# A change to a kernel

A Trainium2 kernel in raw Bass. Each change is traced through the code before it is run; then its result is given, and at the end why.

## The inputs

From the reference program:

~~~python
D_MODEL = 1024
BATCH = 1
SEQ = 256
DEPTH = 2
GRID_W = 64
Q_BLOCK = 128
HEAD_DIM = 64
ROPE_THETA = 10000.0
EPS = 1e-6
NEG_INF = -1e30
A_HEADS = 8
A_KV_HEADS = 2
B_HEADS = 8
B_BRANCHES = ((128, 1), (512, 4), (2048, 16))
NUM_BUCKETS = 32
REL_MAX_DISTANCE = 1024
C_HEADS = 16
C_Q_RANK = 256
C_KV_RANK = 128
C_NOPE_DIM = 64
C_ROPE_DIM = 32
C_V_DIM = 64
D_FF = 4 * D_MODEL
A_Q_W = A_HEADS * HEAD_DIM
A_KV_W = A_KV_HEADS * HEAD_DIM
B_W = B_HEADS * HEAD_DIM
AB_IN_W = A_Q_W + 2 * A_KV_W + 3 * B_W
AB_OUT_IN = A_Q_W + B_W
C_DOWN_W = C_Q_RANK + C_KV_RANK + C_ROPE_DIM
C_QK_DIM = C_NOPE_DIM + C_ROPE_DIM
C_OUT_IN = C_HEADS * C_V_DIM
N_EVEN = (DEPTH + 1) // 2
N_ODD = DEPTH // 2
N_MIXERS = 4
RMS_EPS = 1e-6
D_FF_2 = ((8 * D_MODEL // 3 + 255) // 256) * 256
DA_HEAD_DIM = 64
DA_HEADS = D_MODEL // (2 * DA_HEAD_DIM)
DA_QBLOCK = 128
RT_HEADS = 4
RT_KEY_DIM = D_MODEL // RT_HEADS
RT_VAL_DIM = 2 * RT_KEY_DIM
RT_CHUNK = 128
SG_WIDTH = 3 * D_MODEL
SG_GROUPS = 8
def setup_inputs(seed=0):
    out = dict(first_inputs(seed))
    for name, value in second_inputs(seed + 1).items():
        if name != "x":
            out[name + "_2"] = value
    return out
def setup_inputs(seed=0):
    import zlib
    import numpy as np
    out = dict(_drawn_inputs(seed))
    spreads = {}
    factors = {'norm_mix_g': 4.603,
     'a_q_norm_g': 8.0,
     'a_k_norm_g': 8.0,
     'c_q_norm_g': 8.0,
     'c_kv_norm_g': 4.633,
     'ffn1_norm_2': 3.913,
     'ffn2_norm_2': 5.488,
     'da_q_gain_2': 7.313,
     'da_k_gain_2': 7.709,
     'da_subln_2': 10.739,
     'rt_subln_2': 58.045}
    for name, (base, spread) in spreads.items():
        noise = np.random.default_rng([zlib.crc32(name.encode()), seed]).standard_normal(out[name].shape)
        drawn = base * np.exp(spread * noise) if base else spread * noise
        out[name] = __import__('jax').numpy.asarray(drawn.astype(out[name].dtype))
    for name, factor in factors.items():
        out[name] = (out[name] * factor).astype(out[name].dtype)
    return out
~~~

## The kernel

This version passes the check below. Parts that the changes do not touch are left out, as marked.

~~~python
from contextlib import ExitStack
import math
import numpy as np
import concourse.bass as bass
from concourse import mybir
F32 = mybir.dt.float32
F32R = mybir.dt.float32r
BF16 = mybir.dt.bfloat16
ALU = mybir.AluOpType
ACT = mybir.ActivationFunctionType
AX_X = mybir.AxisListType.X
P = 128
T = 256
TB = T // P
D = 1024
KC = D // P
SLAB = 2048
IN_W = SLAB // KC
OUT_K = SLAB // D
RAW = 6
SPLIT = 3
EPS = 1e-6
WARM = 9
FINAL_Q = 4
HD = 64
A_HEADS, B_HEADS, C_HEADS, DA_HEADS, RT_HEADS = 8, 8, 16, 8, 4
C_NOPE, C_ROPE, C_RANK = 64, 32, 256
C_QK = C_NOPE + C_ROPE
# ... lines 29 to 44 left out
FIRST = {}
# ... lines 46 to 80 left out
C_ID, C_ONES, C_BLK, C_ROTA, C_ROTC, C_FLIP = (k * P for k in range(6))
C_HOT = 6 * P
C_CNT = C_HOT + REL
# ... lines 84 to 89 stand in the diff
    return static if i is None else i * step + static
def program(nc, weights, x, gains, columns, consts, rel_bias, lam, rope_gain, scratch, out):
    with ExitStack() as ctx:
        def sb(name, shape, dt=F32):
            return ctx.enter_context(nc.sbuf_tensor(name, shape, dt))
# ... lines 95 to 97 left out
        whi = sb("whi", [P, SPLIT, SLAB], F32R)
        wlo = sb("wlo", [P, SPLIT, SLAB], F32R)
        h = sb("h", [P, TB, D])
        xn = sb("xn", [P, TB * D])
        xhl = sb("xhl", [P, KC, 2, T], F32R)
        xh, xl = xhl[:, :, 0, :], xhl[:, :, 1, :]
        hid = sb("hid", [P, 3, 2 * T])
        hidh = sb("hidh", [P, 3, 2, T], F32R)
# ... lines 106 to 112 stand in the diff
        first_cols, ident = first_in[:, 0:KC], first_in[:, KC:KC + P]
        zero = sb("zero", [P, 512], BF16)
# ... lines 115 to 122 left out
        rstd8 = sb("rstd8", [P, 2, 8])
# ... lines 124 to 128 left out
        rstd = sb("rstd", [P, TB])
        mx = sb("mx", [P, 4, TB])
        nmx = sb("nmx", [P, 4, TB])
        den = sb("den", [P, 4, TB])
# ... lines 133 to 139 stand in the diff
        up = [ups[:, k, :] for k in range(4)]
        accs = ctx.enter_context(nc.psum_tensor("accs", [P, 4, 512], F32))
# ... lines 142 to 144 left out
        slab_used = sem("slab_used")
# ... lines 146 to 148 left out
        tabs_loaded = sem("tabs_loaded")
# ... lines 150 to 164 left out
        def S(name):
            if name not in SEMS:
                SEMS[name] = sem(name)
            return SEMS[name]
        def W(part, n, k, lo, hi, width=IN_W):
            return part[:, n % SPLIT, k * width + lo:k * width + hi]
        def first_high(act, part):
            half = slice(part * SLAB // 2, (part + 1) * SLAB // 2)
# ... lines 173 to 176 left out
            nc.scalar.copy(whi[:, 0, half], raw[:, 0, half]).then_inc(S("first_half") if part == 0 else hi_ready, 1)
        def first_low(dve, part):
            half = slice(part * SLAB // 2, (part + 1) * SLAB // 2)
# ... lines 180 to 185 left out
        def split_high(act, m, i=None):
            act.wait_ge(raw_loaded[m % RAW], after(16 * (m // RAW + 1), i, 16))
            if m >= SPLIT:
                act.wait_ge(slab_used, after(m - SPLIT + 1, i, RAW))
            nc.scalar.copy(whi[:, m % SPLIT, :], raw[:, m % RAW, :]).then_inc(hi_ready, 1)
        def split_low(dve, m, i=None):
            dve.wait_ge(hi_ready, after(m + 1, i, RAW))
            nc.vector.tensor_tensor(wlo[:, m % SPLIT, :], raw[:, m % RAW, :],
                                    whi[:, m % SPLIT, :].bitcast(F32),
                                    ALU.subtract).then_inc(lo_ready, 1)
        def three(out_ap, sh, sl, mh, ml, first, last):
            nc.tensor.matmul(out_ap, sh, mh, start=first, stop=False)
            nc.tensor.matmul(out_ap, sh, ml, start=False, stop=False)
            return nc.tensor.matmul(out_ap, sl, mh, start=False, stop=last)
        def project_features(n, bank, blocks=(0, 1)):
# ... lines 201 to 216 left out
        def project_wide(n, banks, blocks=(0, 1)):
            for j in blocks:
                bank = banks[j]
# ... lines 220 to 227 left out
        def project_tokens(n, bank, lo=0, hi=IN_W, blocks=range(TB)):
# ... lines 229 to 235 left out
        def project_out(n, fh, fl, first=False, last=False, blocks=range(TB), halves=range(2),
                        rows=range(OUT_K)):
# ... lines 238 to 270 left out
        def first_tokens(pe, n, q, bank):
            def part(t, first, low):
                for k in range(first, first + 4):
                    dst = bank[:, t * T:(t + 1) * T]
# ... lines 275 to 436 left out
        def bring_table(function):
            slot = int(function == ACT.Exp)
            nc.scalar.activation(table_sb[:, slot:slot + 1], eps[:, :], function)
# ... lines 440 to 592 left out
        def spread(dst, column):
            heads = column.shape[1]
# ... lines 595 to 601 left out
        sub_o = sb("sub_o", [P, 2 * T])[:, :]
# ... lines 603 to 651 left out
        def feed_tensor(pe, name, kind, s, i, per):
# ... lines 653 to 661 left out
            else:
                pe.wait_ge(S("feed_hidden_low"), after(FED[name] + g + 1, i, per))
                project_out(n, lambda k: hidh[:, g % per, k, :], lambda k: hidl[:, g % per, k, :],
                            first=g == 0 and i is None).then_inc(slab_used, 1)
# ... lines 666 to 744 left out
        def area(chunk, n):
            return big[:, chunk * T:(chunk + n) * T].rearrange("p (c n) -> p c n", n=T)
        qa, ka, qb, kb_ = area(0, 4), area(4, 1), area(5, 4), area(9, 4)
        va = big[:, 13 * T:14 * T].rearrange("p (t n) -> p t n", t=TB)
        vb = big[:, 14 * T:18 * T].rearrange("p (t n) -> p t n", t=TB)
# ... lines 750 to 758 stand in the diff
        HEADS = A_HEADS + B_HEADS
        AB_PAIRS = HEADS // 2
        A_PAIRS = A_HEADS // 2
        rope_rows = tabs[:, T:2 * T]
# ... lines 763 to 782 left out
        def head_bank(u):
            return up[u % 2]
# ... lines 785 to 791 left out
        def ab_tensor(pe):
# ... lines 793 to 848 left out
            def turn(u):
# ... lines 850 to 925 left out
        def ab_scalar(act):
# ... lines 927 to 934 left out
            def root(i):
                act.wait_ge(S("ab_sums"), i + 1)
                act.wait_ge(S("scale_ready"), SCALES.index("ab_eps") + 1)
                g = GROUPS[KINDS[i]]
                for t in range(TB):
                    ins = nc.scalar.activation(std8[:, i % 2, g * t:g * t + g], sums8[:, i % 2, g * t:g * t + g],
                                               ACT.Sqrt, bias=eps_ab[:, t:t + 1], scale=1.0 / HD)
                ins.then_inc(S("ab_std"), 1)
# ... lines 943 to 946 left out
            def v_copy(s, dst, lo):
                act.wait_ge(slab_used, n_ab + s + 1)
                act.wait_ge(rstd_ready, ROOTS[0] + 1)
                for t in range(TB):
                    ins = nc.scalar.activation(dst[:, t, :], ab_bank(s)[:, t * T + lo:(t + 1) * T], ACT.Copy,
                                               scale=rstd[:, t:t + 1])
                ins.then_inc(S("ab_v"), 1)
# ... lines 954 to 1010 left out
        def ab_vector(dve):
# ... lines 1012 to 1030 left out
            def roped(i):
# ... lines 1032 to 1035 left out
                unit, cross, dst = (by_head(tok_view(tile, kind)) for tile in (unit_tok, cross_tok, roped_tok))
# ... lines 1037 to 1040 left out
                cos, sin = (rope_tab[:, at + k, :, :].unsqueeze(2).broadcast_to([P, TB, g, HD]) for k in range(2))
# ... lines 1042 to 1049 left out
            def plain(i):
                s = (3, 4, 6, 7)[i]
                at = 2 * (i >= 2)
                dst = (qb, kb_)[i % 2][:, at:at + 2, :]
# ... lines 1054 to 1108 left out
            for c in range(1, 8):
                front(2 * c)
                front(2 * c + 1)
                if c == 1:
                    dve.wait_ge(S("rope_ready"), 7)
                    nc.vector.tensor_tensor(roped_tok, roped_tok, cross_tok, ALU.add).then_inc(S("ab_roped"), 1)
# ... lines 1115 to 1127 left out
        def table_vector(dve):
            dve.wait_ge(S("rel_table"), 1)
            nc.vector.scalar_tensor_tensor(tab_sb[:, :], up[3][:, :], 8.0, cnt_sb[:, :],
                                           ALU.mult, ALU.add).then_inc(S("rel_sum"), 1)
# ... lines 1132 to 1136 left out
        n_c = FIRST["c_in"]
        n_co = FIRST["c_out"]
        C_BASE = A_HEADS + B_HEADS
        cqh, cql, ckh, ckl = hidh[:, 0, :, :], hidl[:, 0, :, :], hidh[:, 1, 0, :], hidl[:, 1, 0, :]
# ... lines 1141 to 1148 stand in the diff
            def down_turn(dst, tok):
                for c in range(2):
                    for t in range(TB):
# ... lines 1152 to 1165 stand in the diff
                for m in range(2):
                    j = 2 * w + m
                    mm = three(bank[:, m * T:(m + 1) * T], whi[:, n % SPLIT, j * P:(j + 1) * P],
                               wlo[:, n % SPLIT, j * P:(j + 1) * P], ckh, ckl, True, True)
                return mm
            def vals(t, hf, bank):
                n = n_c + 3
# ... lines 1173 to 1194 stand in the diff
                for kb in range(TB):
                    for b in range(TB):
                        mm = nc.tensor.transpose(turn_bank[:, kb * T + b * P:kb * T + (b + 1) * P],
                                                 prob4[:, u % 4, b * T + kb * P:b * T + (kb + 1) * P], ident)
                mm.then_inc(S("att_turned"), 1)
# ... lines 1200 to 1205 stand in the diff
                        mm = nc.tensor.matmul(value_bank[half(m), 0:T], vc[:, kb, 64 * u:64 * u + 64],
                                              hid[:, m, kb * T:(kb + 1) * T], start=kb == 0, stop=kb == TB - 1)
                        if kb == TB - 1:
                            mm.then_inc(S("att_o"), 1)
            def out_piece(s, t, half_):
                return project_out(n_co + s, *features(2 * s), first=s == 0, blocks=(t,), halves=(half_,))
            first_tokens(pe, n_c, 2, accs[:, 0, :]).then_inc(slab_used, 1)
            pe.wait_ge(lo_ready, n_c + 2)
            project_tokens(n_c + 1, accs[:, 1, :], blocks=(0,))
            pe.wait_ge(S("c_down"), 1)
            down_turn(up[0], cq_tok).then_inc(S("c_turned"), 1)
# ... lines 1217 to 1283 stand in the diff
            turn(10)
            scores(6)
            turn(11)
            pe.wait_ge(lo_ready, n_co + 2)
            pe.wait_ge(S("att_o_low"), C_BASE // 2 + 4)
# ... lines 1289 to 1298 left out
            pe.wait_ge(lo_ready, n_co + 3)
            pe.wait_ge(S("att_o_low"), C_BASE // 2 + 6)
# ... lines 1301 to 1305 left out
            last_slabs(pe, n_co + 2, features(4), features(6), 3, begun=True,
                       ready=lambda: pe.wait_ge(S("att_o_low"), C_BASE // 2 + 8))
        def c_scalar(act):
            def gained(dst, src, column):
                return nc.scalar.activation(dst, src, ACT.Copy, scale=cols[:, column:column + 1])
            def root(i):
                act.wait_ge(S("c_sq"), i + 1)
                for t in range(TB):
# ... lines 1314 to 1324 stand in the diff
                    act.wait_ge(S("att_turned"), C_BASE + u - 3)
                for b in range(TB):
                    nc.scalar.activation(prob4[:, u % 4, b * T:(b + 1) * T], head_bank(u)[:, b * T:(b + 1) * T],
                                         ACT.Exp, bias=nmx[:, u % 4, b:b + 1], scale=scale_c[:, b:b + 1],
                                         accum_out=den[:, u % 4, b:b + 1]).then_inc(S("att_exp"), 1)
            def turned_copy(u):
                act.wait_ge(S("att_turned"), C_BASE + u + 1)
                act.wait_ge(S("att_o"), C_BASE + u - 1)
                nc.scalar.copy(hid[:, u % 2, :], turn_bank[:, :]).then_inc(S("att_turned_copy"), 1)
            def o_high(c):
                act.wait_ge(S("att_o"), C_BASE + 2 * c + 2)
                nc.scalar.copy(xh[:, c, :], value_bank[:, 0:T]).then_inc(S("att_o_high"), 1)
            split_high(act, n_c + 2)
            raw_root_scalar(act, 2)
            act.wait_ge(slab_used, n_c + 1)
            nc.scalar.copy(cq_tok, accs[:, 0, :]).then_inc(S("c_down"), 1)
            split_high(act, n_c + 3)
            act.wait_ge(S("c_turned"), 1)
# ... lines 1343 to 1345 left out
            act.wait_ge(slab_used, n_c + 2)
            for t in range(TB):
                ins = nc.scalar.activation(c_junk[:, t * P:(t + 1) * P], accs[:, 1, t * T:t * T + P], ACT.Square,
                                           accum_out=c_sums[:, 0, t:t + 1])
# ... lines 1350 to 1441 stand in the diff
                                        ALU.max).then_inc(S("att_max"), 1)
# ... lines 1443 to 1445 left out
            def back(u):
                dve.wait_ge(S("att_exp"), TB * (C_BASE + u + 1))
                nc.vector.reciprocal(rden[:, u % 4, :], den[:, u % 4, :]).then_inc(S("att_rden"), 1)
                dve.wait_ge(S("att_rden"), C_BASE + u + 1)
# ... lines 1450 to 1453 left out
            def o_low(c):
                dve.wait_ge(S("att_o_high"), C_BASE // 2 + c + 1)
# ... lines 1456 to 1461 left out
            split_low(dve, n_c + 2)
            dve.wait_ge(S("c_xh"), 1)
            for c in range(2):
                ins = nc.vector.scalar_tensor_tensor(cql[:, c, :], up[0][:, c * T:(c + 1) * T],
# ... lines 1466 to 1502 stand in the diff
            front(2)
            front(3)
# ... lines 1505 to 1518 stand in the diff
            o_low(2)
            back(7)
            split_low(dve, n_co)
            front(8)
            front(9)
# ... lines 1524 to 1538 stand in the diff
        PAIRS = DA_HEADS // 2
# ... lines 1540 to 1719 left out
            def v_copy(p):
                act.wait_ge(slab_used, n_d + 3 * p + 3)
                if p >= 2:
                    act.wait_ge(S("d_values"), 2 * (p - 1))
                act.wait_ge(rstd_ready, ROOTS[6] + 1)
                for t in range(TB):
                    ins = nc.scalar.activation(vd[:, p % 2, t, :], v_bank[:, t * T:(t + 1) * T], ACT.Copy,
                                               scale=rstd[:, t:t + 1])
                ins.then_inc(S("d_v"), 1)
# ... lines 1729 to 1736 left out
            def root(p, t):
                act.wait_ge(S("d_sums"), 2 * p + t + 1)
                act.wait_ge(S("scale_ready"), SCALES.index("eps") + 1)
                nc.scalar.activation(std8[:, t, :], ssum8[:, t, :], ACT.Sqrt, bias=eps_raw[:, t:t + 1],
                                     scale=1.0 / HD).then_inc(S("d_std"), 1)
# ... lines 1742 to 2216 left out
        def _(pool):
# ... lines 2218 to 2220 left out
            pool.dma_start(rope_rows[:, :], rope_gain.broadcast_to([P, 4 * HD])).then_inc(S("rope_rows"), 16)
            pool.wait_ge(x_loaded[1], 16)
            pool.dma_start(rel_sb[:, :].rearrange("p (c h) -> p c h", h=B_HEADS),
                           rel_bias.unsqueeze(1).broadcast_to([NB, COPIES, B_HEADS])).then_inc(S("rel_loaded"), 16)
            pool.dma_start(hot_sb, consts[0:NB, C_HOT:C_HOT + REL]).then_inc(S("rel_loaded"), 16)
            pool.dma_start(cnt_sb, consts[:, C_CNT:C_CNT + REL]).then_inc(S("rel_loaded"), 16)
# ... lines 2227 to 2234 left out
            pool.dma_start(lamb[:, :], lam.broadcast_to([P, 4 * HD])).then_inc(lam_loaded, 16)
            pool.wait_ge(S("rel_sum"), 1)
            spread_to = bass.AP(scratch.tensor, 0, [[REL, P], [COPIES * B_HEADS * REL, B_HEADS], [1, REL]])
            pool.dma_start(spread_to, tab_sb.unsqueeze(1).broadcast_to([P, B_HEADS, REL])).then_inc(S("rel_stored"), 16)
            unit, cross, dst = (by_head(tok_view(tile, "q1")) for tile in (unit_tok, cross_tok, roped_tok))
            cos, sin = (rope_tab[:, k, :, :].unsqueeze(2).broadcast_to([P, TB, 4, HD]) for k in range(2))
# ... lines 2241 to 2244 left out
            nc.gpsimd.tensor_tensor(dst, unit, cos, ALU.mult).then_inc(S("rope_ready"), 1)
            for lo in (0, HD // 2):
                nc.gpsimd.tensor_tensor(cross[:, :, :, lo:lo + HD // 2], unit[:, :, :, HD // 2 - lo:HD - lo],
                                        sin[:, :, :, lo:lo + HD // 2], ALU.mult).then_inc(S("rope_ready"), 1)
            pool.wait_ge(S("rope_ready"), 7)
            pool.wait_ge(S("rel_stored"), 16)
# ... lines 2251 to 2257 stand in the diff
                pool.dma_start(gain[:, :], gains[s:s + 1, :].broadcast_to([P, D])).then_inc(gain_loaded, 16)
                if q == 2:
                    c_pool(pool)
                if q == FINAL_Q:
                    pool.wait_ge(S("feed_hidden_low"), FED["mlp1"] + 1)
                    pool.dma_start(final_gain, gains[4:5, :].broadcast_to([P, D])).then_inc(S("final_gain"), 16)
# ... lines 2264 to 2275 left out
                    for t, lo, hi in PIECES:
# ... lines 2277 to 2283 stand in the diff
                        nc.gpsimd.tensor_scalar(slope_dist[:, u % 2, :], dist, 8.0 * 2.0 ** (-8.0 * (u + 1) / DA_HEADS),
                                                None, ALU.mult).then_inc(S("d_slope"), 1)
                if q == 6:
                    pool.wait_ge(S("d_slope"), DA_HEADS)
                    pool.dma_start(tabs[:, :], consts[:, C_DEC:C_ALL]).then_inc(S("decay_loaded"), 16)
        @block.scalar
        def _(act):
# ... lines 2291 to 2294 left out
            act.dma_start(tabs[:, 0:T], consts[:, C_TAB:C_TAB + T]).then_inc(S("rope_loaded"), 16)
# ... lines 2296 to 2316 left out
        def _(dve):
# ... lines 2318 to 2324 stand in the diff
            c_vector(dve)
# ... lines 2326 to 2341 left out
            for k, lo in enumerate((512, 768)):
                if k == 0:
                    dve.wait_ge(slab_used, SLABS)
                nc.vector.scalar_tensor_tensor(h[:, 1, lo:lo + 256], accs[:, 3, lo - 512:lo - 256],
                                               scale_out[:, SCALED[9] % 2, 1:2],
                                               h[:, 1, lo:lo + 256], ALU.mult, ALU.add).then_inc(h_ready, 1)
        @block.tensor
        def _(pe):
            pe.wait_ge(filled, 1)
# ... lines 2351 to 2357 stand in the diff
            run_feed_tensor(pe, "swi0", "swi", FINAL_Q, 5)
# ... lines 2359 to 2379 left out
def constants():
# ... lines 2381 to 2396 left out
    ang = np.concatenate([angles(t // 64, HD // 2), angles(t % 64, HD // 2)], axis=-1)
    angc = angles(t, C_ROPE)
    p = np.arange(P)
    turn = np.arange(HD)
# ... lines 2401 to 2408 stand in the diff
        at = C_TAB + 4 * T + b * P
        c[:, at:at + width] = np.where(gap >= 0, -gap, -1e30)
# ... lines 2411 to 2416 left out
def in_slabs(w):
    n = w.shape[1] // IN_W
    return w.reshape(KC, P, n, IN_W).transpose(2, 1, 0, 3).reshape(n, P, SLAB)
# ... lines 2420 to 2424 left out
def feed_order(ins, outs):
    order = []
    for g in range(len(outs) + 1):
        if g < len(outs):
            order += [part[g] for part in ins]
        if g >= 1:
# ... lines 2431 to 2437 stand in the diff
    wq = w[:, 0:512].reshape(D, A_HEADS, HD)[:, a_order].reshape(D, 512)
    part = list(in_slabs(np.concatenate([wq, w[:, 512:]], axis=1)))
    slabs += [part[k] for k in (2, 0, 1, 3, 5, 7, 4, 6, 8)]
    w = i["ab_w_out"][0]
    wa = w[0:512].reshape(A_HEADS, HD, D)[a_order].reshape(512, D)
    slabs += list(out_slabs(np.concatenate([wa, w[512:]], axis=0)))
    def mlp(k):
        return feed_order([in_slabs(i["mlp_w1"][k])], out_slabs(i["mlp_w2"][k]))
    def swi(win, wout):
# ... lines 2447 to 2460 stand in the diff
    slabs += mlp(1)
    slabs += swi(i["ffn1_w_in_2"][0], i["ffn1_w_out_2"][0])
# ... lines 2463 to 2486 left out
    def rows(g):
# ... lines 2488 to 2504 left out
~~~

## The check

Each version is built for the chip and then run in the instruction-level simulator with its race detector on. The run must end, and the outputs must be finite and agree with the reference within bounds. A version can fail by a data race, a semaphore race, a deadlock, NaN or inf, wrong values, a read of memory that it has not written, or a refusal by the build. The simulator fills memory that was never written with NaN and refuses most reads of bytes that still belong to an earlier tile.

## Change 1, to the kernel above

~~~diff
--- before.py
+++ after.py
@@ -84,6 +84,7 @@
 C_TAB = C_CNT + REL
 C_DEC = C_TAB + 4 * T + TB * T
 C_ALL = C_DEC + RT_HEADS * TB * T
+KR_TAB = 4 * T + T + P
 G_AQ, G_AK, G_CQ, G_CKV, G_DQ, G_DK, G_SUB, G_RT = 0, 1, 2, 4, 5, 6, 7, 8
 G_ALL = G_RT + RT_HEADS * RT_DV // P
 def after(static, i, step):
@@ -106,7 +107,6 @@
         hidl = sb("hidl", [P, 3, 2, T], F32R)
         big = sb("big", [P, 40 * T])
         gain = sb("gain", [P, D])
-        rotc = sb("rotc", [P, P])[:, :]
         tabs = sb("tabs", [P, 2048])
         cols = sb("cols", [P, G_ALL])
         first_in = sb("first_in", [P, KC + P])
@@ -133,7 +133,8 @@
         rden = sb("rden", [P, 4, TB])
         rlam = sb("rlam", [P, 2, TB])
         ls = sb("ls", [P, 8])
-        cosC, sinC = (tabs[:, k * T:(k + 1) * T] for k in (2, 3))
+        q_turns = tabs[:, 2 * T:4 * T].rearrange("p (m n) -> p m n", m=2)
+        kr_turns = tabs[:, KR_TAB:6 * T].rearrange("p (t n) -> p t n", t=TB)
         lamb = tabs[:, 6 * T:7 * T]
         decay = tabs[:, 0:RT_HEADS * TB * T].rearrange("p (h n) -> p h n", h=RT_HEADS)
         ups = ctx.enter_context(nc.psum_tensor("ups", [P, 4, 512], F32))
@@ -750,9 +751,8 @@
         toep = big[:, 18 * T:18 * T + B_HEADS * WIN].rearrange("p (h n) -> p h n", h=B_HEADS)
         def half(u):
             return slice(64 * (u % 2), 64 * (u % 2) + 64)
-        qc, kc, qr_c = area(0, 8), area(8, 8), area(16, 4)
-        kr_c, kr_cos = big[:, 20 * T:21 * T], big[:, 21 * T:22 * T]
-        q_cos = area(22, 2)
+        q_full, k_full = area(0, C_HEADS), area(C_HEADS, C_HEADS)
+        k_sides = k_full.rearrange("p (c m) n -> p c m n", m=2)
         vc = big[:, 32 * T:40 * T].rearrange("p (t n) -> p t n", t=TB)
         n_ab = FIRST["ab_in"]
         n_abo = FIRST["ab_out"]
@@ -1141,8 +1141,7 @@
         cq_tok = xn[:, 0:2 * T]
         ckv_tok = xn[:, 2 * T:4 * T].rearrange("p (t n) -> p t n", t=TB)
         c_junk = xn[:, 4 * T:5 * T]
-        kr_rows = xn[:, 6 * T:7 * T]
-        q_ropes = hid[:, 2, :]
+        kr_terms = hid[:, 2, 0:TB * 2 * C_ROPE].rearrange("p (t n) -> p t n", t=TB)
         scale_c = sb("scale_c", [P, TB])
         c_sums = sb("c_sums", [P, 2, TB])
         def c_tensor(pe):
@@ -1152,14 +1151,13 @@
                         mm = nc.tensor.transpose(dst[:, c * T + t * P:c * T + (t + 1) * P],
                                                  tok[:, t * T + c * P:t * T + (c + 1) * P], ident)
                 return mm
-            def queries(s, w, bank):
+            def queries(w, bank):
+                n = n_c + (2 if w < 4 else 4)
                 for m in range(2):
-                    j = 2 * w + m
+                    j = 2 * (w % 4) + m
                     for k in range(2):
-                        mm = three(bank[:, m * T:(m + 1) * T],
-                                   W(whi, n_c + s, k, j * P, (j + 1) * P, 768),
-                                   W(wlo, n_c + s, k, j * P, (j + 1) * P, 768),
-                                   cqh[:, k, :], cql[:, k, :], k == 0, k == 1)
+                        mm = three(bank[:, m * T:(m + 1) * T], W(whi, n, k, j * P, (j + 1) * P, D),
+                                   W(wlo, n, k, j * P, (j + 1) * P, D), cqh[:, k, :], cql[:, k, :], k == 0, k == 1)
                 return mm
             def keys(w, bank):
                 n = n_c + 3
@@ -1173,22 +1171,19 @@
                 sl = slice(1024 + hf * 512, 1536 + hf * 512)
                 return three(bank, ckh[:, t * P:(t + 1) * P], ckl[:, t * P:(t + 1) * P],
                              whi[:, n % SPLIT, sl], wlo[:, n % SPLIT, sl], True, True)
-            def query_turn(s, bank):
-                pe.wait_ge(S("c_taken"), (1, 7)[s])
-                nc.tensor.matmul(bank, rotc, q_ropes, start=True, stop=True).then_inc(S("c_qrot"), 1)
             def scores(c):
-                if c >= 1:
-                    pe.wait_ge(S("att_exp"), TB * (C_BASE + 2 * c))
-                for b in range(TB):
-                    for m in range(2):
-                        nc.tensor.matmul(head_bank(m)[:, b * T:(b + 1) * T], qc[half(m), c, b * P:(b + 1) * P],
-                                         kc[half(m), c, :], start=True, stop=False)
-                    for m in range(2):
-                        rows = slice(64 * m + 32 * (c % 2), 64 * m + 32 * (c % 2) + C_ROPE)
-                        mm = nc.tensor.matmul(head_bank(m)[:, b * T:(b + 1) * T], qr_c[rows, c // 2, b * P:(b + 1) * P],
-                                              kr_c[rows, :], start=False, stop=True)
-                        if b == 1:
-                            mm.then_inc(S("att_scores"), 1)
+                pe.wait_ge(S("c_q_taken"), c + 1)
+                pe.wait_ge(S("c_k_taken"), c // 2 + 1)
+                if c == 1:
+                    pe.wait_ge(S("c_kr_spread"), 32)
+                for m in range(2):
+                    if c >= 1:
+                        pe.wait_ge(S("att_exp"), TB * (C_BASE + 2 * c - 1 + m))
+                    for b in range(TB):
+                        mm = nc.tensor.matmul(head_bank(m)[:, b * T:(b + 1) * T],
+                                              q_full[:, 2 * c + m, b * P:(b + 1) * P], k_full[:, 2 * c + m, :],
+                                              start=True, stop=True)
+                    mm.then_inc(S("att_scores"), 1)
             def turn(u):
                 pe.wait_ge(S("att_probs"), TB * (C_BASE + u + 1))
                 pe.wait_ge(S("att_turned_copy"), C_BASE + u)
@@ -1200,6 +1195,8 @@
             def values(c):
                 pe.wait_ge(S("att_turned_copy"), C_BASE + 2 * c + 2)
                 pe.wait_ge(S("att_o_low"), C_BASE // 2 + c)
+                if c in (0, 4):
+                    pe.wait_ge(S("c_v_taken"), 2 if c == 0 else 4)
                 for kb in range(TB):
                     for m in range(2):
                         u = 2 * c + m
@@ -1217,67 +1214,65 @@
             project_tokens(n_c + 1, accs[:, 1, :], blocks=(1,)).then_inc(slab_used, 1)
             pe.wait_ge(lo_ready, n_c + 3)
             pe.wait_ge(S("c_xl"), 1)
-            queries(2, 2, accs[:, 2, :]).then_inc(S("c_q"), 1)
-            queries(2, 0, accs[:, 3, :]).then_inc(S("c_q"), 1)
+            queries(0, accs[:, 2, :]).then_inc(S("c_q"), 1)
+            queries(1, accs[:, 3, :]).then_inc(S("c_q"), 1)
+            queries(2, accs[:, 0, :]).then_inc(S("c_q"), 1)
             pe.wait_ge(S("c_down"), 2)
             down_turn(up[1], xn[:, 2 * T:4 * T]).then_inc(S("c_turned"), 1)
-            queries(2, 1, accs[:, 0, :]).then_inc(slab_used, 1)
-            pe.wait_ge(S("c_kr"), 1)
-            nc.tensor.matmul(up[3][:, 0:T], rotc, kr_rows, start=True, stop=True).then_inc(S("c_krot"), 1)
-            query_turn(0, up[2])
+            pe.wait_ge(S("c_q_taken"), 1)
+            queries(3, accs[:, 2, :]).then_inc(slab_used, 1)
             pe.wait_ge(lo_ready, n_c + 4)
             pe.wait_ge(S("c_xl"), 2)
-            keys(0, accs[:, 1, :]).then_inc(S("c_q"), 1)
-            pe.wait_ge(S("c_taken"), 1)
-            vals(0, 0, accs[:, 2, :]).then_inc(S("c_q"), 1)
-            pe.wait_ge(S("c_taken"), 2)
-            vals(1, 0, accs[:, 3, :]).then_inc(S("c_q"), 1)
-            pe.wait_ge(S("c_taken"), 3)
-            pe.wait_ge(S("c_qrope"), 1)
-            pe.wait_ge(S("c_krope"), 1)
+            keys(0, accs[:, 1, :]).then_inc(S("c_k"), 1)
+            pe.wait_ge(S("c_q_taken"), 2)
+            vals(0, 0, accs[:, 3, :]).then_inc(S("c_v"), 1)
+            pe.wait_ge(S("c_q_taken"), 3)
+            vals(1, 0, accs[:, 0, :]).then_inc(S("c_v"), 1)
+            pe.wait_ge(S("c_kr"), 2)
             scores(0)
-            pe.wait_ge(S("c_taken"), 4)
-            keys(1, accs[:, 0, :]).then_inc(S("c_q"), 1)
-            keys(2, accs[:, 1, :]).then_inc(S("c_q"), 1)
-            pe.wait_ge(S("c_v"), 1)
-            vals(0, 1, accs[:, 2, :]).then_inc(S("c_q"), 1)
+            pe.wait_ge(S("c_k_taken"), 1)
+            keys(1, accs[:, 1, :]).then_inc(S("c_k"), 1)
+            pe.wait_ge(S("c_q_taken"), 4)
+            vals(0, 1, accs[:, 2, :]).then_inc(S("c_v"), 1)
+            pe.wait_ge(S("c_v_taken"), 1)
+            keys(2, accs[:, 3, :]).then_inc(S("c_k"), 1)
             turn(0)
             scores(1)
             turn(1)
             pe.wait_ge(lo_ready, n_c + 5)
-            pe.wait_ge(S("c_v"), 2)
-            queries(4, 2, accs[:, 3, :]).then_inc(S("c_q"), 1)
+            pe.wait_ge(S("c_v_taken"), 2)
+            queries(4, accs[:, 0, :]).then_inc(S("c_q"), 1)
             values(0)
-            pe.wait_ge(S("c_taken"), 5)
-            queries(4, 0, accs[:, 0, :]).then_inc(S("c_q"), 1)
             turn(2)
             scores(2)
             turn(3)
-            pe.wait_ge(S("c_v"), 3)
-            keys(3, accs[:, 2, :]).then_inc(S("c_q"), 1)
+            queries(5, accs[:, 1, :]).then_inc(S("c_q"), 1)
             values(1)
-            query_turn(1, accs[:, 1, :])
+            pe.wait_ge(S("c_v_taken"), 3)
+            queries(6, accs[:, 2, :]).then_inc(S("c_q"), 1)
             turn(4)
             scores(3)
             turn(5)
-            vals(1, 1, accs[:, 3, :]).then_inc(slab_used, 1)
+            pe.wait_ge(S("c_q_taken"), 6)
+            keys(3, accs[:, 1, :]).then_inc(S("c_k"), 1)
+            vals(1, 1, accs[:, 0, :]).then_inc(slab_used, 1)
             values(2)
-            pe.wait_ge(S("c_taken"), 8)
-            queries(4, 1, accs[:, 0, :]).then_inc(slab_used, 1)
+            pe.wait_ge(S("c_k_taken"), 3)
+            queries(7, accs[:, 3, :]).then_inc(slab_used, 1)
             turn(6)
-            pe.wait_ge(S("c_qrope"), 2)
             scores(4)
             turn(7)
             pe.wait_ge(lo_ready, n_co + 1)
-            pe.wait_ge(S("c_taken"), 10)
             pe.wait_ge(S("att_o_low"), C_BASE // 2 + 2)
+            pe.wait_ge(S("c_v_taken"), 4)
             out_piece(0, 0, 0)
             values(3)
+            pe.wait_ge(S("c_k_taken"), 4)
             out_piece(0, 0, 1)
             turn(8)
             scores(5)
             turn(9)
-            pe.wait_ge(S("c_v"), 4)
+            pe.wait_ge(S("c_q_taken"), 8)
             out_piece(0, 1, 0)
             values(4)
             out_piece(0, 1, 1).then_inc(slab_used, 1)
@@ -1314,11 +1309,21 @@
                     ins = nc.scalar.activation(std8[:, i, t:t + 1], c_sums[:, i, t:t + 1], ACT.Sqrt,
                                                bias=eps_ab[:, t:t + 1], scale=1.0 / (C_RANK if i else P))
                 ins.then_inc(S("c_std"), 1)
-            def ropes(bank):
-                nc.scalar.copy(q_ropes, bank).then_inc(S("c_taken"), 1)
-            def heads(dst, first, bank):
-                nc.scalar.copy(dst[:, first:first + 2, :], bank.rearrange("p (c n) -> p c n", c=2)
-                               ).then_inc(S("c_taken"), 1)
+            def take_keys(w, bank):
+                if w < 3:
+                    act.wait_ge(S("c_k"), w + 1)
+                else:
+                    act.wait_ge(S("c_k"), 4)
+                for m in range(2):
+                    ins = nc.scalar.copy(k_sides[half(m), 2 * w:2 * w + 2, m, :],
+                                         bank[half(m), :].rearrange("p (c n) -> p c n", c=2))
+                ins.then_inc(S("c_k_taken"), 1)
+            def take_values(t, hf, bank):
+                if t == 1 and hf == 1:
+                    act.wait_ge(slab_used, n_c + 4)
+                else:
+                    act.wait_ge(S("c_v"), 2 * hf + t + 1)
+                nc.scalar.copy(vc[:, t, hf * 512:hf * 512 + 512], bank).then_inc(S("c_v_taken"), 1)
             def exps(u):
                 act.wait_ge(S("att_neg_max"), C_BASE + u + 1)
                 if u >= 4:
@@ -1350,92 +1355,71 @@
             ins.then_inc(S("c_sq"), 1)
             act.wait_ge(S("scale_ready"), SCALES.index("c_eps") + 1)
             root(0)
-            act.wait_ge(S("c_q"), 1)
-            ropes(accs[:, 2, :])
             act.wait_ge(S("c_down"), 1)
             for t in range(TB):
-                ins = nc.scalar.activation(xn[:, (5 + 2 * t) * T:(6 + 2 * t) * T], cq_tok[:, t * T:(t + 1) * T], ACT.Square,
-                                           accum_out=c_sums[:, 1, t:t + 1])
+                ins = nc.scalar.activation(xn[:, (5 + 2 * t) * T:(6 + 2 * t) * T], cq_tok[:, t * T:(t + 1) * T],
+                                           ACT.Square, accum_out=c_sums[:, 1, t:t + 1])
             ins.then_inc(S("c_sq"), 1)
+            root(1)
+            bring_table(ACT.Exp)
             act.wait_ge(S("c_turned"), 2)
-            nc.scalar.copy(kr_rows, up[1][:, T:2 * T]).then_inc(S("c_kr"), 1)
             gained(ckh, up[1][:, 0:T], G_CKV).then_inc(S("c_xh"), 1)
-            root(1)
-            act.wait_ge(S("c_q"), 2)
-            heads(qc, 0, accs[:, 3, :])
-            bring_table(ACT.Exp)
-            act.wait_ge(S("c_q"), 3)
-            heads(kc, 0, accs[:, 1, :])
-            act.wait_ge(slab_used, n_c + 3)
-            heads(qc, 2, accs[:, 0, :])
-            split_high(act, n_c + 4)
+            nc.scalar.copy(k_sides[half(1), 0, 0, :], up[1][half(1), T:2 * T]).then_inc(S("c_kr"), 1)
+            nc.scalar.copy(k_sides[half(0), 0, 1, :], up[1][half(0), T:2 * T]).then_inc(S("c_kr"), 1)
+            take_keys(0, accs[:, 1, :])
+            take_values(0, 0, accs[:, 3, :])
+            take_values(1, 0, accs[:, 0, :])
             exps(0)
             exps(1)
-            act.wait_ge(S("c_q"), 6)
-            heads(kc, 2, accs[:, 0, :])
+            split_high(act, n_c + 4)
             turned_copy(0)
+            take_keys(1, accs[:, 1, :])
             turned_copy(1)
             exps(2)
             exps(3)
-            act.wait_ge(S("c_q"), 7)
-            heads(kc, 4, accs[:, 1, :])
+            take_values(0, 1, accs[:, 2, :])
             o_high(0)
-            act.wait_ge(S("c_q"), 9)
-            act.wait_ge(S("c_qrope"), 1)
-            ropes(accs[:, 3, :])
             turned_copy(2)
+            take_keys(2, accs[:, 3, :])
             turned_copy(3)
             exps(4)
             exps(5)
             o_high(1)
             turned_copy(4)
-            act.wait_ge(S("c_q"), 10)
-            heads(qc, 4, accs[:, 0, :])
             split_high(act, n_co)
             turned_copy(5)
             exps(6)
             exps(7)
+            take_keys(3, accs[:, 1, :])
+            take_values(1, 1, accs[:, 0, :])
             o_high(2)
             turned_copy(6)
-            act.wait_ge(S("c_q"), 11)
-            heads(kc, 6, accs[:, 2, :])
-            act.wait_ge(slab_used, n_c + 5)
-            heads(qc, 6, accs[:, 0, :])
+            split_high(act, n_co + 1)
             for c in range(4, 8):
                 turned_copy(2 * c - 1)
                 exps(2 * c)
                 exps(2 * c + 1)
                 o_high(c - 1)
                 turned_copy(2 * c)
-                if c < 7:
-                    split_high(act, n_co + c - 3)
+                if c in (4, 6):
+                    split_high(act, n_co + c // 2)
             turned_copy(15)
             o_high(7)
             split_high(act, n_co + 4)
         def c_pool(pool):
-            pool.wait_ge(tabs_loaded, 32)
-            wide_cos = cosC.unsqueeze(1).broadcast_to([P, 2, T])
-            wide_q = q_ropes.rearrange("p (c n) -> p c n", c=2)
-            pool.wait_ge(S("c_taken"), 1)
-            nc.gpsimd.tensor_tensor(q_cos, wide_q, wide_cos, ALU.mult).then_inc(S("c_cos"), 1)
-            pool.wait_ge(S("c_kr"), 1)
-            nc.gpsimd.tensor_tensor(kr_cos, kr_rows, cosC, ALU.mult).then_inc(S("c_cos"), 1)
-            pool.wait_ge(S("c_taken"), 7)
-            nc.gpsimd.tensor_tensor(q_cos, wide_q, wide_cos, ALU.mult).then_inc(S("c_cos"), 1)
+            for m in range(2):
+                pool.wait_ge(S("c_kr"), m + 1)
+                pool.dma_start(k_sides[half(1 - m), 1:8, m, :],
+                               k_sides[half(1 - m), 0:1, m, :].broadcast_to([64, 7, T])
+                               ).then_inc(S("c_kr_spread"), 16)
         def c_vector(dve):
-            def query_rope(s, bank):
-                dve.wait_ge(S("c_qrot"), s + 1)
-                dve.wait_ge(S("c_qrope") if s else S("c_krope"), 1)
-                turned_q = bank.rearrange("p (c n) -> p c n", c=2)
-                cross = sub_o.rearrange("p (c n) -> p c n", c=2)
-                nc.vector.tensor_tensor(cross, turned_q, sinC.unsqueeze(1).broadcast_to([P, 2, T]), ALU.mult
-                                        ).then_inc(S("c_qmul"), 1)
-                dve.wait_ge(S("c_qmul"), s + 1)
-                dve.wait_ge(S("c_cos"), 1 + 2 * s)
-                nc.vector.tensor_tensor(qr_c[:, 2 * s:2 * s + 2, :], q_cos, cross, ALU.add
-                                        ).then_inc(S("c_qrope"), 1)
-            def v_copy(t, hf, bank):
-                nc.vector.tensor_copy(vc[:, t, hf * 512:hf * 512 + 512], bank).then_inc(S("c_v"), 1)
+            def take_queries(w, bank):
+                if w in (3, 7):
+                    dve.wait_ge(slab_used, n_c + (3 if w == 3 else 5))
+                else:
+                    dve.wait_ge(S("c_q"), w + 1 - (w > 3))
+                nc.vector.tensor_tensor(q_full[:, 2 * w:2 * w + 2, :], bank.rearrange("p (c n) -> p c n", c=2),
+                                        q_turns, ALU.mult).then_inc(S("c_q_taken"), 1)
             def front(u):
                 dve.wait_ge(S("att_scores"), C_BASE + u + 1)
                 nc.vector.tensor_reduce(mx[:, u % 4, :], head_bank(u).rearrange("p (b n) -> p b n", b=TB), AX_X,
@@ -1466,37 +1450,40 @@
                                                      cols[:, G_CQ + c:G_CQ + c + 1], cqh[:, c, :].bitcast(F32),
                                                      ALU.mult, ALU.subtract)
             ins.then_inc(S("c_xl"), 1)
+            split_low(dve, n_c + 3)
+            dve.wait_ge(S("c_sq"), 1)
+            for t in range(TB):
+                nc.vector.scalar_tensor_tensor(kr_terms[:, t, :], accs[:, 1, t * T + P:t * T + P + 2 * C_ROPE],
+                                               rstd[:, t:t + 1], kr_turns[:, t, :], ALU.mult, ALU.mult
+                                               ).then_inc(S("c_kr_terms"), 1)
+            dve.wait_ge(S("c_kr_terms"), TB)
+            for t in range(TB):
+                cos_part, sin_part = (kr_terms[:, t, k * C_ROPE:(k + 1) * C_ROPE].unsqueeze(1).broadcast_to(
+                    [P, 4, C_ROPE]) for k in range(2))
+                nc.vector.tensor_tensor(ckv_tok[:, t, P:T].rearrange("p (r n) -> p r n", r=4), cos_part, sin_part,
+                                        ALU.add)
             dve.wait_ge(S("c_std"), 1)
             nc.vector.reciprocal(rstd8[:, 0, 0:TB], std8[:, 0, 0:TB]).then_inc(S("c_rstd"), 1)
             dve.wait_ge(S("c_rstd"), 1)
             for t in range(TB):
-                nc.vector.tensor_scalar(ckv_tok[:, t, 0:P], accs[:, 1, t * T:t * T + P], rstd8[:, 0, t:t + 1], None,
-                                        ALU.mult)
-                ins = nc.vector.tensor_scalar(ckv_tok[:, t, P:T], accs[:, 1, t * T + P:(t + 1) * T],
-                                              rstd[:, t:t + 1], None, ALU.mult)
+                ins = nc.vector.tensor_scalar(ckv_tok[:, t, 0:P], accs[:, 1, t * T:t * T + P], rstd8[:, 0, t:t + 1],
+                                              None, ALU.mult)
             ins.then_inc(S("c_down"), 1)
-            split_low(dve, n_c + 3)
+            take_queries(0, accs[:, 2, :])
+            take_queries(1, accs[:, 3, :])
             dve.wait_ge(S("c_xh"), 2)
             nc.vector.scalar_tensor_tensor(ckl, up[1][:, 0:T], cols[:, G_CKV:G_CKV + 1], ckh.bitcast(F32),
                                            ALU.mult, ALU.subtract).then_inc(S("c_xl"), 1)
-            dve.wait_ge(S("c_krot"), 1)
-            nc.vector.tensor_tensor(sub_o[:, T:2 * T], up[3][:, 0:T], sinC, ALU.mult).then_inc(S("c_kmul"), 1)
-            dve.wait_ge(S("c_kmul"), 1)
-            dve.wait_ge(S("c_cos"), 2)
-            nc.vector.tensor_tensor(kr_c, kr_cos, sub_o[:, T:2 * T], ALU.add).then_inc(S("c_krope"), 1)
-            query_rope(0, up[2])
+            take_queries(2, accs[:, 0, :])
+            take_queries(3, accs[:, 2, :])
             dve.wait_ge(S("c_std"), 2)
             nc.vector.reciprocal(rstd8[:, 1, 0:TB], std8[:, 1, 0:TB]).then_inc(S("c_rstd"), 1)
             dve.wait_ge(S("c_rstd"), 2)
             nc.vector.tensor_scalar(scale_c[:, :], rstd8[:, 1, 0:TB], C_QK ** -0.5, None, ALU.mult
                                     ).then_inc(S("c_rstd"), 1)
             dve.wait_ge(S("c_rstd"), 3)
-            dve.wait_ge(S("c_q"), 4)
-            v_copy(0, 0, accs[:, 2, :])
             front(0)
             front(1)
-            dve.wait_ge(S("c_q"), 5)
-            v_copy(1, 0, accs[:, 3, :])
             back(0)
             back(1)
             split_low(dve, n_c + 4)
@@ -1505,14 +1492,14 @@
             back(2)
             o_low(0)
             back(3)
-            dve.wait_ge(S("c_q"), 8)
-            v_copy(0, 1, accs[:, 2, :])
+            take_queries(4, accs[:, 0, :])
             front(4)
             front(5)
             back(4)
             o_low(1)
             back(5)
-            query_rope(1, accs[:, 1, :])
+            take_queries(5, accs[:, 1, :])
+            take_queries(6, accs[:, 2, :])
             front(6)
             front(7)
             back(6)
@@ -1524,15 +1511,16 @@
             back(8)
             o_low(3)
             back(9)
-            dve.wait_ge(slab_used, n_c + 4)
-            v_copy(1, 1, accs[:, 3, :])
+            take_queries(7, accs[:, 3, :])
+            split_low(dve, n_co + 1)
             for c in range(5, 8):
                 front(2 * c)
                 front(2 * c + 1)
                 back(2 * c)
                 o_low(c - 1)
                 back(2 * c + 1)
-                split_low(dve, n_co + c - 4)
+                if c != 6:
+                    split_low(dve, n_co + (2 if c == 5 else 3))
             o_low(7)
         n_d = FIRST["da_in"]
         n_do = FIRST["da_out"]
@@ -2251,7 +2239,6 @@
             diagonals = bass.AP(scratch.tensor, P - 1, [[B_HEADS * REL - 1, P], [REL, B_HEADS], [1, WIN]])
             pool.dma_start(toep, diagonals).then_inc(S("rel_read"), 16)
             pool.dma_start(tabs[:, 2 * T:C_DEC - C_TAB], consts[:, C_TAB + 2 * T:C_DEC]).then_inc(tabs_loaded, 16)
-            pool.dma_start(rotc, consts[:, C_ROTC:C_ROTC + P]).then_inc(tabs_loaded, 16)
             for q in range(1, 10):
                 pool.wait_ge(xn_ready, 3 * q)
                 s = q if q < FINAL_Q else q + 1
@@ -2277,7 +2264,7 @@
                         nc.gpsimd.tensor_scalar(h[:, t, lo:hi], h_gained[:, t, lo:hi], final_rstd[:, t:t + 1], None,
                                                 ALU.mult).then_inc(h_ready, 1)
                 if q == 5:
-                    pool.wait_ge(tabs_loaded, 32)
+                    pool.wait_ge(tabs_loaded, 16)
                     for u in range(DA_HEADS):
                         if u >= 2:
                             pool.wait_ge(S("d_biased"), 4 * (u - 1))
@@ -2318,7 +2305,7 @@
             norm_vector(dve, 0, 0, FIRST["ab_in"])
             ab_vector(dve)
             dve.wait_ge(cols_loaded, 16)
-            dve.wait_ge(tabs_loaded, 32)
+            dve.wait_ge(tabs_loaded, 16)
             norm_vector(dve, 1, 1, FIRST["mlp0"], 0)
             run_feed(dve, "mlp0", "mlp", feed_vector)
             norm_vector(dve, 2, 2, FIRST["c_in"], 1)
@@ -2351,7 +2338,6 @@
             stay_warm(WARM)
             pe.wait_ge(mats_loaded, 16)
             ab_tensor(pe)
-            pe.wait_ge(tabs_loaded, 32)
             run_feed_tensor(pe, "mlp0", "mlp", 1, 2)
             c_tensor(pe)
             run_feed_tensor(pe, "mlp1", "mlp", 3, FINAL_Q)
@@ -2401,8 +2387,14 @@
     signed = np.where(turn < HD // 2, -1.0, 1.0)
     for k, table in enumerate([np.cos(ang)[:, turn % 32], np.sin(ang)[:, turn % 32] * signed]):
         c[:, C_TAB + k * P:C_TAB + (k + 1) * P] = table.reshape(TB, P, HD).transpose(1, 0, 2).reshape(P, TB * HD)
-    for k, table in enumerate([np.cos(angc)[:, p % 16], np.sin(angc)[:, p % 16]]):
-        c[:, C_TAB + (2 + k) * T:C_TAB + (3 + k) * T] = table.T
+    turn = np.arange(C_ROPE)
+    cosc = np.cos(angc)[:, turn % 16]
+    sinc = np.sin(angc)[:, turn % 16] * np.where(turn < C_ROPE // 2, -1.0, 1.0)
+    ones = np.ones((T, C_NOPE))
+    for k, table in enumerate([[ones, cosc, sinc], [cosc, sinc, ones]]):
+        c[:, C_TAB + (2 + k) * T:C_TAB + (3 + k) * T] = np.concatenate(table, axis=1).T
+    c[:, C_TAB + KR_TAB:C_TAB + 6 * T] = np.stack([cosc, sinc], axis=1).reshape(
+        TB, P, 2, C_ROPE).transpose(1, 0, 2, 3).reshape(P, TB * 2 * C_ROPE)
     for b in range(TB):
         width = (b + 1) * P
         gap = (b * P + p)[:, None] - t[None, 0:width]
@@ -2431,7 +2423,6 @@
             order.append(outs[g - 1])
     return order
 def pack(i):
-    zeros = np.zeros
     a_order = np.arange(A_HEADS).reshape(2, 4).T.reshape(-1)
     slabs = []
     w = i["ab_w_in"][0]
@@ -2447,14 +2438,14 @@
         return feed_order([in_slabs(win[:, :D_FF2]), in_slabs(win[:, D_FF2:])], out_slabs(wout))
     slabs += mlp(0)
     w = i["c_w_down"][0]
-    slabs += list(in_slabs(np.concatenate([w[:, 0:384]] + [w[:, 384:416]] * 4, axis=1)))
-    w = i["c_w_uq"][0].reshape(2, P, 2, 8, C_QK)
-    queries = []
-    for s in range(2):
-        part = np.concatenate([w[:, :, s, :, 0:C_NOPE].reshape(2, P, 512),
-                               w[:, :, s][:, :, [0, 2, 1, 3, 4, 6, 5, 7], C_NOPE:].reshape(2, P, 256)], axis=2)
-        part = part.transpose(1, 0, 2).reshape(P, 1536)
-        queries.append(np.concatenate([part, zeros((P, SLAB - 1536), np.float32)], axis=1))
+    swapped = (np.arange(C_ROPE) + C_ROPE // 2) % C_ROPE
+    kr = w[:, 384:416]
+    slabs += list(in_slabs(np.concatenate([w[:, 0:384], kr, kr[:, swapped], kr, kr[:, swapped]], axis=1)))
+    w = i["c_w_uq"][0].reshape(2, P, C_HEADS, C_QK)
+    nope, rope = w[..., 0:C_NOPE], w[..., C_NOPE:]
+    full = np.stack([np.concatenate([nope, rope, rope[..., swapped]], axis=3)[:, :, 0::2],
+                     np.concatenate([rope, rope[..., swapped], nope], axis=3)[:, :, 1::2]], axis=3)
+    queries = list(full.reshape(2, P, 2, D).transpose(2, 1, 0, 3).reshape(2, P, SLAB))
     w = i["c_w_ukv"][0].reshape(P, C_HEADS, 2 * HD)
     slabs += [queries[0], np.concatenate([w[:, :, 0:HD].reshape(P, D), w[:, :, HD:].reshape(P, D)], axis=1), queries[1]]
     slabs += list(out_slabs(i["c_w_out"][0]))
~~~

### Trace

1. Hunks in order.
- `KR_TAB` = 4T+T+P = 1408. `rotc`, `cosC` and `sinC` are removed; `q_turns` is tabs 512:1024 and `kr_turns` is tabs 1408:1536.
- `q_full` is big 0:16T, `k_full` is 16T:32T, and `k_sides` is a view of the latter. `kr_terms` is hid[:,2,0:128].
- PE: `queries`, `scores`, `values` and the main order change, over banks accs 0..3 and up 0/1. Semaphores are c_q, c_k, c_v, c_q_taken, c_k_taken, c_v_taken, c_kr and c_kr_spread.
- ACT: `take_keys`, `take_values`, kr copies, moved slab splits. Pool: two broadcast DMAs. DVE: `take_queries`, kr rope in token layout, moved `split_low`.
- `tabs_loaded` waits go from 32 to 16. Tables and weight packing change.

2. Table space. The gap table for b=1 starts at 4T+128 and is 256 wide, so it ends at 4T+384 = 1408, exactly `KR_TAB`. The new piece is TB*2*32 = 128 wide and ends at 6T. The pool DMA loads 2T to `C_DEC - C_TAB` = 6T, so all of it is covered. One DMA remains on `tabs_loaded`; `dve.wait_ge(tabs_loaded, 16)` precedes every DVE read, and only DVE reads the two views in C. Removing PE's wait is harmless because PE no longer reads `rotc`.

3. Query packing. `full` is [2,P,8,2,128], reshaped to [2,P,2,1024] and transposed to (s,P,k,1024). `W(whi, n, k, j*P, (j+1)*P, D)` reads k*1024+j*128, which matches. w<4 uses slab n_c+2 and w>=4 uses n_c+4; `slabs` places queries[0], kv, queries[1] at n_c+2, +3, +4. Correct.

4. Rope algebra. An even head has q rows [nope, rope, swapped] times [1, cos, signed sin]; its k rows 64..127 must be kr twice. An odd head has [rope, swapped, nope] and k rows 0..63 kr twice. The DVE sum `cos_part + sin_part`, repeated four times, fills ckv_tok columns P:T, and after the transpose up[1][:,T:2T] holds four copies of kr. `k_sides[half(1), 0, 0, :]` and `k_sides[half(0), 0, 1, :]` are the right sides. `take_keys` writes half(m) with side m, where keys leave even nope in rows 0..63 and odd in 64..127. The dot product is nope·nope + (q cos + q_swapped sin)·kr. The sign is -1 for the first 16, giving x1 cos - x2 sin. The query norm still comes through `scale_c`, and the rope is linear.

5. Who writes each k row before its read? `scores(0)` needs slots 0 and 1: `c_kr` 2 and `c_k_taken` 1. `scores(1)` waits `c_kr_spread` 32, the full sum of two 16-counts, so both DMAs have landed. Keys w fill pairs 2w and 2w+1, and the wait c//2+1 matches. Query pair c is written by `take_queries(c)`, and the wait is c+1. Values c=0 waits 2 and c=4 waits 4. Every byte has a writer.

6. Does the `c_q` count fit? Increments come from w=0,1,2,4,5,6, so w=4 waits 4, w=5 waits 5, w=6 waits 6. w=3 and 7 wait slab_used n_c+3 and n_c+5. Slab increments in PE order are n_c+1, n_c+2, queries(3), vals(1,1), queries(7), giving n_c+3, +4, +5. They fit.

7. accs reuse. accs2: queries(0), taken 1, queries(3), taken 4, vals(0,1), v_taken 3, queries(6), q_taken 8 before `out_piece(0,1,0)`. accs3: queries(1), taken 2, vals(0,0), v_taken 1, keys(2), k_taken 3, queries(7), q_taken 8. accs0: queries(2), taken 3, vals(1,0), v_taken 2, queries(4), q_taken 6, vals(1,1), v_taken 4. accs1: tokens, `c_down` 2, keys(0), k_taken 1, keys(1), k_taken 2 in `scores(2)`, queries(5), q_taken 6, keys(3), k_taken 4. Each overwrite has its wait.

8. up banks. `scores` m=0 waits exps of 2c-1 heads, which includes head 2c-2 of bank 0; m=1 waits 2c, covering head 2c-1. Before `scores(0)`, `c_xl` 2 and `c_kr` 2 cover the readers of up[1], and `c_xl` 1 covers up[0].

9. Deadlock by hand. Start: DVE reaches `c_down` 2 after `split_low(n_c+3)`, whose high split ACT issues before waiting on `c_turned` 1. PE then turns; DVE takes 0 and 1, waits `c_xh` 2 from ACT, gives `c_xl` 2, and PE goes on. Middle: PE wants q_taken 6 after turn(5); DVE does back(5), then take 5, with queries(5) already issued. Late: PE wants q_taken 8 after turn(9); DVE does back(9), then take 7, with queries(7) issued earlier. `split_low(n_co+2)` at c=5 needs ACT after turned_copy(8), which depends on no later DVE work. `split_high(n_co+3)` needs slab_used n_co+1 from `out_piece(0,1,1)`, before turn(10). `split_high(n_co+1)` needs n_c+4, and ACT has already consumed vals(1,1). No cycle.

10. kr terms. DVE reads accs1 after `c_sq` 1, so ACT's squares are finished and slab_used n_c+2 is implied. The read-back of `kr_terms` waits `c_kr_terms` TB. The sums lack an increment, but later DVE tensor_scalars carry `c_down`; VectorE is strict FIFO per the Trainium skill's PSUM page. hid[:,2] belonged to the finished feed.

11. Bank sharing among readers. ACT now issues `gained(ckh, up[1][:, 0:T], ...)` with `c_xh` first and then two copies from up[1][:,T:2T]. DVE waits only `c_xh` 2 before reading up[1][:,0:T], so two engines can read one bank together. The Trainium skill's PSUM page lists read against read in a bank and quadrant as a collision on silicon. Does the check flag it? The bytes are disjoint and both sides only read. Printed `v_copy` in the passing AB phase reads one column range of a bank after `slab_used` and `rstd_ready` alone; the DVE reader of the other range is left out, so this suggests tolerance without proving it. This stays open as the chief risk.

12. Legality. The pool DMA destination keeps partitions in dim 0 (64) and broadcasts only its source. ACT copies keep start partition 64 or 0 on both sides. The fp32 matmul has K=128 and N=256. SBUF shrinks by `rotc`.

13. Weighing. Algebra, counts and reuse close. The riskiest new access is the pair of reads on up[1] after `c_xh`; no write overlaps them, and the next writer is held by `pe.wait_ge(S("c_kr"), 2)` and `c_xl` 2. The forecast is a pass, with a PSUM bank conflict as the alternative.

Verdict before the run: it passes the check (chance of passing: 70 in 100).

### Result

The version failed with a data race.

~~~text
PsumBankConflict: PSUM bank conflict (core 0): DVE READ(ups) and the earlier Activation READ(ups) both use PSUM bank 1, partitions 0-31, and nothing orders them: the earlier instruction is Activation instruction #212 and engine DVE is only synchronized with Activation instructions through #210.
Prior Instruction I-631 : ACT TensorCopy out=[dt.float32@big_set+4352:[[10240, 64], [1, 256]]] in=[dt.float32@ups_set+768:[[2048, 64], [1, 256]]]  update:S[c_kr]++1
Current Instruction I-2410 : DVE TensorScalarPtr wait:S[c_xh]>=2 out=[dt.float32r@hidl_set+512:[[1536, 128], [1, 256]]] in=[dt.float32@ups_set+512:[[2048, 128], [1, 256]], dt.float32@cols_set+4:[[24, 128], [1, 1]], dt.float32@hidh_set+512:[[1536, 128], [1, 256]]] op0=AluOpType.mult reverse0=False op1=AluOpType.subtract reverse1=False apply_transpose=False is_tensor_scalar_addr=False is_scalar_tensor_tensor=True is_tensor_tensor_scan=False negate_second_output=False  update:S[c_xl]++1
~~~

## Trying a fix

Step 11 found this fault: DVE's read of `up[1][:, 0:T]`, bank 1 of `ups`, waits only for `c_xh` 2, Activation #210, while both `c_kr` copies follow. The message names #212, the `half(0)` copy. A DVE wait for `c_kr` 2 orders both.

~~~diff
--- before.py
+++ after.py
@@ -1473,4 +1473,5 @@
             take_queries(1, accs[:, 3, :])
             dve.wait_ge(S("c_xh"), 2)
+            dve.wait_ge(S("c_kr"), 2)
             nc.vector.scalar_tensor_tensor(ckl, up[1][:, 0:T], cols[:, G_CKV:G_CKV + 1], ckh.bitcast(F32),
                                            ALU.mult, ALU.subtract).then_inc(S("c_xl"), 1)
~~~

The wait orders the DVE read after both ACT copies. It adds no cycle, because those copies follow `c_turned` 2, which needs nothing later from DVE, and no count changes. The other bank reuses pair readers with their next writers. What remains is a later fault that this one hid, most likely in the new query and key order or in left-out lines; the weight is on a pass. Chance of passing: 85 in 100.

The patched version passed the check.

The run confirms that a DVE wait for `c_kr` 2 closes the conflict; the patched version was not run on a chip. The patch cures the fault: both `c_kr` copies now precede the DVE read. It gives up that overlap and makes `keys(0)`, which waits for `c_xl` 2, wait for both copies too. Another place, which was not run, is ACT's order: both copies before `gained`. That `c_xh` is #210 is inferred from the order of the lines.

## Why change 1 failed

The rule goes by bank and 32-partition quadrant, not by bytes, and a read against a read counts. It comes from the message and the Trainium skill's PSUM page, which measured ScalarE and VectorE reads of disjoint columns raising `PSUM_COLLISION`, with wrong data. Before the change, `nc.scalar.copy(kr_rows, up[1][:, T:2 * T])` stood ahead of `gained`, so `c_xh` 2 covered ACT's reads of the bank.

The trace in hindsight. Step 11 found the exact pair and quoted the silicon rule. It then treated the finding as something the check might tolerate, on the strength of the AB `v_copy`, whose DVE counterpart is not printed. Step 13 turned this into a pass because "no write overlaps them", which is not the rule.

Step 8 accounted for the next writer of `up[1]` but not for its two readers against each other. The removed `kr_rows` line, compared with the new order on ACT, would have shown that the change took the protection away.

Step 10 leaned on "strict FIFO" to let a later increment cover the unsignalled rope sums. No printed run faults those sums.

To carry over. When a change reorders one engine's PSUM reads around a semaphore increment, check that another engine waiting on it is ordered against every access in the same bank and quadrant, reads at other columns included.
